# A change to a kernel

A Trainium2 kernel in raw Bass. Each change is traced through the code before it is run; then its result is given, and at the end why.

## The inputs

From the reference program:

~~~python
D_MODEL = 1024
BATCH = 1
SEQ = 256
DEPTH = 1
N_MEM = 256
SC_WIDTH = D_MODEL
SC_KERNEL = 3
CF_WIDTH = D_MODEL
CF_KERNEL = 31
XA_HEADS = 4
XA_HEAD_DIM = D_MODEL // XA_HEADS
PEER_HEADS = 8
PEER_NKEYS = 128
PEER_TOPK = 16
PEER_QDIM = 256
PEER_HALF = PEER_QDIM // 2
PEER_EXPERTS = PEER_NKEYS * PEER_NKEYS
PEER_CHUNK = 128
IN_COLS = 3 * SC_WIDTH + 2 * CF_WIDTH + 2 * D_MODEL
EPS = 1e-6
N_HEADS_A = 8
N_KV_A = 2
HEAD_DIM_A = 64
WINDOW = 128
BLOCK = 128
N_HEADS_B = 8
QK_NOPE = 64
QK_ROPE = 32
V_DIM_B = 64
Q_LORA = 256
KV_LORA = 128
ROPE_THETA = 10000.0
D_FF = 4 * D_MODEL
WIDTH_A = N_HEADS_A * HEAD_DIM_A
WIDTH_B = N_HEADS_B * V_DIM_B
KV_WIDTH_A = N_KV_A * HEAD_DIM_A
Q_HEAD_B = QK_NOPE + QK_ROPE
KV_HEAD_B = QK_NOPE + V_DIM_B
SPLITS = (D_MODEL, D_MODEL, WIDTH_A, KV_WIDTH_A, KV_WIDTH_A, Q_LORA, KV_LORA, QK_ROPE)
D_IN = int(sum(SPLITS))
SPLIT_IDX = tuple(int(i) for i in np.cumsum(SPLITS)[:-1])
_drawn_inputs = setup_inputs
def setup_inputs(seed=0):
    out = dict(first_inputs(seed))
    for name, value in second_inputs(seed + 1).items():
        if name != "x":
            out[name + "_2"] = value
    return out
def setup_inputs(seed=0):
    import zlib
    import numpy as np
    out = dict(_drawn_inputs(seed))
    spreads = {}
    factors = {'cf_b_pw1': 2.769,
     'cf_ln_g': 2.745,
     'cf_ln_b': 2.704,
     'norm_xa_g': 5.932,
     'norm_mem_g': 4.809,
     'q_a_norm_2': 7.439,
     'kv_a_norm_2': 4.657,
     'post_norm_mix_2': 3.743,
     'pre_norm_mlp_2': 12.825,
     'post_norm_mlp_2': 16.539,
     'sinks_2': 5.993}
    for name, (base, spread) in spreads.items():
        noise = np.random.default_rng([zlib.crc32(name.encode()), seed]).standard_normal(out[name].shape)
        drawn = base * np.exp(spread * noise) if base else spread * noise
        out[name] = __import__('jax').numpy.asarray(drawn.astype(out[name].dtype))
    for name, factor in factors.items():
        out[name] = (out[name] * factor).astype(out[name].dtype)
    return out
~~~

## The kernel

This version passes the check below. Parts that the changes do not touch are left out, as marked.

~~~python
from contextlib import ExitStack
import concourse.bass as bass
from concourse import mybir
F32, F32R, BF16 = mybir.dt.float32, mybir.dt.float32r, mybir.dt.bfloat16
I32, U32 = mybir.dt.int32, mybir.dt.uint32
ALU = mybir.AluOpType
ACT = mybir.ActivationFunctionType
AX = mybir.AxisListType.X
P = 128
SEQ = 256
D = 1024
DT = D // P
NC = SEQ // P
# ... lines 14 to 16 left out
PH, NKEYS, TOPK = 8, 128, 16
HA, HDA, KVA = 8, 64, 2
HB, NOPE, ROPE = 8, 64, 32
# ... lines 20 to 23 left out
PAIRS = PH // 2
SEEN = 3 * P
ROWS_EARLY, ROWS_LATE = 5, 11
GROUP = 4
DIAGS = 8
# ... lines 29 to 56 left out
def plan():
    p, split = [], {}
    def add(weight, blocks, name, per, engine, first=0):
        for n, b in enumerate(blocks):
            p.append((weight, b, [(name, first + n * per + j) for j in range(per)], engine))
    def other(name, n, engine, first=0):
        p.append((None, 0, [(name, first + i) for i in range(n)], engine))
# ... lines 64 to 80 left out
    for b in range(PH):
# ... lines 82 to 96 left out
    split["qb", HB - 1] = "w_q_b_2", 0
    for i in range(HA + HB + 3):
# ... lines 99 to 102 left out
        elif i == 1:
            p.append(("w_kv_b_2", 0, [("kn", h) for h in range(HB)], "dve"))
        elif i == 2:
            other("vb", 4, "act")
        elif i == 3:
            other("krot", 1, "dve")
            p.append(("w_q_b_2", 0, [("qb", h) for h in range(HB // 2)], "act"))
        elif i == 4:
            other("qb", HB // 2, "act", HB // 2)
# ... lines 112 to 131 left out
LOADS = [(weight, b) for weight, b, _, _ in PLAN if weight]
# ... lines 133 to 135 left out
LOAD_OF = {tile: LOAD_AT[weight, b] for weight, b, tiles, _ in PLAN if weight for tile in tiles}
# ... lines 137 to 148 left out
QUERIES = range(BEFORE_GATHERS - PH + 1, BEFORE_GATHERS + 1)
# ... lines 150 to 174 left out
NORMS = [("mix", 8), ("mem", 8), ("ln_mean", 8), ("ln_var", 8), ("xa", 8), ("peer", 8), ("post_mix", 8), ("mlp", 8)]
# ... lines 176 to 178 left out
NORMED = {}
# ... lines 180 to 184 left out
SPLITS = {"h1": (8, 0, 0, None), "mem": (8, 1, 0, None), "sc": (8, 0, 0, ("gcf", 7)), "pw": (8, 1, 0, ("k", 7)),
# ... lines 186 to 205 left out
UNITS = [("x", h) for h in range(XH)] + [("a", h) for h in range(HA)] + [("b", h) for h in range(HB)]
PV_TILES = {"a": "apv", "b": "bpv"}
U2 = NC * SEQ
def two_blocks(nc, T):
    ctx = ExitStack()
    with ctx:
# ... lines 212 to 215 left out
        W = DT * SEQ
# ... lines 217 to 221 left out
        h_norm = sb("h_norm", W)
# ... lines 223 to 240 left out
        probs = sb("probs", 2 * U2)
        probs_t = squares[:, 0:2 * U2]
        pos_i = cos_t[:].bitcast(I32)
        row_max = sb("row_max", 2 * NC)
        neg_max = sb("neg_max", 2 * NC)
        row_sum = sb("row_sum", 2 * NC)
        sink_e = sb("sink_e", 2 * NC)
        row_all = sb("row_all", 2 * NC)
        row_inv = sb("row_inv", 2 * NC)
        def shared(*tensors):
            with ExitStack() as scope:
                return [scope.enter_context(nc.sbuf_tensor(name, [P, words], dt)) for name, words, dt in tensors]
        K2 = 2 * TOPK
        sb("row_pad", 64)
        (rows_late,) = shared(("rows_late", ROWS_LATE * 2 * D, F32))
        raw = sb("raw", RING * SLOT)
        w_hi = sb("w_hi", RING * SLOT, F32R)
# ... lines 258 to 269 stand in the diff
        (sig, cf_in, cx_in, c_buf, cf_acc, gate_sc, gate_cf) = shared(
            ("sig", W, F32),
            ("cf_in", DT * CFW, F32),
            ("cx_in", DT * CXW, F32),
            ("c_buf", W, F32),
# ... lines 275 to 281 stand in the diff
        def x_half(c, half):
            return x_res[:].rearrange("p (t s) -> p t s", t=DT)[:, 4 * half:4 * half + 4, c * P:(c + 1) * P]
        def x_piece(c, k):
            return x_res[:, k * SEQ + c * P:k * SEQ + (c + 1) * P]
        def h_piece(c, k):
            return squares[:, c * D + k * P:c * D + (k + 1) * P]
        def h_tile(k):
            return squares[:].rearrange("p (c t s) -> p t c s", c=NC, t=DT)[:, k]
        def by_chunk(tile):
            return tile.rearrange("p (c s) -> p c s", c=NC)
        def expert_rows(k):
            if k < ROWS_EARLY:
                return rows_early[:, k * 2 * D:(k + 1) * 2 * D]
            at = LATE_PLACES[k - ROWS_EARLY]
            return rows_late[:, at * 2 * D:(at + 1) * 2 * D]
        (gate_a, gate_b, q_a, k_a, v_a, c_q, c_kv, k_r, q_b, k_b, v_b, o_a, alibi) = shared(
            ("gate_a", W, F32), ("gate_b", W, F32), ("q_a", 4 * SEQ, F32), ("k_a", KVA * SEQ, F32),
            ("v_a", NC * P, F32), ("c_q", 2 * SEQ, F32), ("c_kv", SEQ, F32), ("k_r", SEQ, F32),
            ("q_b", HB * SEQ, F32), ("k_b", HB * SEQ, F32), ("v_b", NC * D, F32), ("o_a", 4 * SEQ, F32),
            ("alibi", 2 * U2, F32))
        lora_squares, seen_t = h_norm[:, 0:2 * U2], h_norm[:, 2 * U2:]
        def seen(buf, u):
            return buf[:, (u % 2) * U2:(u % 2) * U2 + SEEN]
        SEEN_BY = (slice(0, P), slice(P, SEEN))
        o_b = q_a
        gain_row, x_tok, y_gained = probs, h_norm, squares
        sum_col, half_col, y_root, y_rstd = row_max, neg_max, row_sum, row_inv
        (hid_hi, hid_lo, hid) = shared(("hid_hi", FH * SEQ, F32R), ("hid_lo", FH * SEQ, F32R), ("hid", 4 * SEQ, F32))
        x_hi.append(hid_hi)
        x_lo.append(hid_lo)
        psum = [ctx.enter_context(nc.psum_tensor(f"bank{i}", [P, 512], F32)) for i in range(8)]
        ACC = psum[0:4]
        STAT, SCORE, TRANS = psum[4], psum[5:7], (psum[7], psum[4])
        Y_ACC = [psum[5:7], (psum[4], psum[7])]
        DOWN_ACC = [psum[5:7], (psum[7], psum[4])]
        H_STAT, X_STAT = psum[5], psum[6]
        RSTD_HALVES = [psum[7][:, SEQ + c * P:SEQ + (c + 1) * P] for c in range(NC)]
# ... lines 319 to 387 left out
        query_landed = [sem(f"query_landed{i}") for i in range(PH - RING)]
        first_known = sem("first_known")
        experts_known = sem("experts_known")
        staged = sem("staged")
        rows_landed = [sem(f"rows_landed{i}") for i in range(TOPK)]
# ... lines 393 to 437 left out
        def whole(i):
# ... lines 439 to 441 left out
            return rows_late[:, LATE_PLACES[at] * 2 * D:LATE_PLACES[at] * 2 * D + words]
# ... lines 443 to 447 left out
        def _(sp):
            for half in range(2):
                tiles = slice(half * DT // 2, (half + 1) * DT // 2)
                sp.dma_start(x_res[:].rearrange("p (t s) -> p t s", t=DT)[:, tiles],
                             T["x_t"].rearrange("(t p) s -> p t s", p=P)[:, tiles]).then_inc(x_landed[half], 16)
            def load(i):
                name, b = LOADS[i]
                if i - RING in PLAIN:
                    sp.wait_ge(acc_ready, LAST_TILE[i - RING] + 1)
                elif i >= RING and i - RING not in WHOLE:
                    engine, n = LO_BY[i - RING]
                    sp.wait_ge(w_lo_ready[engine], n)
                elif i - RING in WHOLE:
                    sp.wait_ge(acc_ready, LAST_TILE[OCCUPANT[slots_of(i)[0]]] + 1)
                sp.dma_start(ring(raw, i), T[name][b]).then_inc(raw_landed[i % RING], 16)
            def load_whole(i):
                name, b = LOADS[i]
                n, at = i - WHOLE[0], WHOLE_SLOT[i]
# ... lines 466 to 471 stand in the diff
            sp.dma_start(ident, T["consts"][:, 0:P]).then_inc(ident_landed, 16)
            load(0)
            load(1)
            sp.dma_start(const[:, P:], T["consts"][:, P:]).then_inc(const_landed, 16)
            load(2)
            sp.dma_start(mem_raw.rearrange("p (t s) -> p t s", t=DT),
                         T["mem_t"].rearrange("(t p) s -> p t s", p=P)).then_inc(mem_landed, 16)
            sp.dma_start(pos_i, T["positions_2"].to_broadcast([P, SEQ])).then_inc(pos_landed, 16)
            sp.dma_start(pos_ci[:], T["positions_col"]).then_inc(pos_landed, 16)
            sp.dma_start(subkeys[:].rearrange("p (a n) -> p a n", a=2), T["subkeys_t"].rearrange("a c n -> c a n")).then_inc(subkeys_landed, 16)
            for i in range(RING, QUERIES[RING]):
                load(i)
            for n in range(RING, PH):
                user = ("q", 7) if n < RING + 2 else ("xo", 3) if n < PH - 1 else ("xo", 5)
                sp.wait_ge(acc_ready, TILE_AT[user] + 1)
                sp.dma_start(query_weights(n), T["w_peer_q"][n]).then_inc(query_landed[n - RING], 16)
            for i in WHOLE:
                load_whole(i)
            for i in range(WHOLE.stop, len(LOADS)):
                if i == LOAD_OF["up", 0]:
                    sp.wait_ge(acc_ready, TILE_AT["oa", 0] + 1)
                    sp.dma_start(gain_row[:, 0:D], T["post_gain"].to_broadcast([P, D])).then_inc(gain_landed, 16)
                load(i)
            for n in range(2 * NC):
                c, half = divmod(n, 2)
                sp.wait_ge(out_ready, n + 1)
                sp.dma_start(T["out"][c * P:(c + 1) * P, half * 512:(half + 1) * 512],
                             ct(x_tok, n, 512)).then_inc(out_stored, 16)
            sp.wait_ge(out_stored, 2 * NC * 16)
        @block.gpsimd
        def _(pool):
            g = nc.gpsimd
            g.memset(mean_d[:], 1.0 / D).then_inc(filled, 1)
            g.memset(zeros[:], 0.0).then_inc(filled, 1)
            g.memset(cf_in[:].rearrange("p (t s) -> p t s", t=DT)[:, :, 0:CFK - 1], 0.0).then_inc(filled, 1)
            g.memset(cx_in[:].rearrange("p (t s) -> p t s", t=DT)[:, :, 0:SCK - 1], 0.0).then_inc(filled, 1)
            g.memset(eps_squared[:], EPS * EPS).then_inc(filled, 1)
            g.memset(eps[:], EPS).then_inc(filled, 1)
            n_lo = [0]
            def subtract_to(last):
                while n_lo[0] <= min(last, len(LOADS) - 1):
                    if n_lo[0] not in WHOLE and n_lo[0] not in PLAIN and LO_BY[n_lo[0]][0] == "pool":
# ... lines 514 to 524 stand in the diff
                            pool.wait_ge(acc_ready, LAST_TILE[QUERIES[n]] + 1)
                    else:
                        pool.wait_ge(rows_free, head * TOPK + (k + 1 - TOPK + DIAGS))
                        pool.sem_inc(slot_seen, 1)
                    g.indirect_dma_start(out=expert_rows(k), out_offset=None, in_=T["peer_uv"],
# ... lines 530 to 542 stand in the diff
                    pool.wait_ge(s_front, u - 1)
                g.tensor_scalar(seen(alibi, u), dist[:], -float(2.0 ** (-(h + 1.0) * 8.0 / HA)), None,
                                ALU.mult).then_inc(alibi_scaled, 1)
                pool.wait_ge(alibi_scaled, u - XH + 1)
                g.tensor_tensor(seen(alibi, u), seen(alibi, u), k_of("band"), ALU.add).then_inc(alibi_ready, 1)
            subtract_to(len(LOADS))
        @block.tensor
        def _(pe):
            tile = [0]
            def open_tile(name, i):
                t = tile[0]
                assert TILE_AT[name, i] == t, (name, i, t)
                if t >= 4:
                    engine, n = FREE_ORDER[t - 4]
# ... lines 557 to 568 left out
            def linear_whole(name, which, wname, b, cols, lo=0, rows=P):
                w = whole_slot(wname, b)
                for j, i in enumerate(which):
# ... lines 572 to 578 left out
            def linear_plain(name, which, i, norm_name):
# ... lines 580 to 586 left out
                outs = [open_tile(name, n) for n in which]
                for k in range(DT):
                    pe.wait_ge(normed, NORMED[norm_name] - DT + k + 1)
                    for j, out in enumerate(outs):
                        at = k * 256 + j * P
                        mm = nc.tensor.matmul(out[:, 0:SEQ], w[:, at:at + P], ct(h_norm, k),
# ... lines 593 to 595 left out
            def halves(x, k, cols=slice(0, SEQ)):
                _, pair, first, _ = SPLITS[x]
                pe.wait_ge(x_lo_ready, split_count(x, k))
                at = k % FH if x == "hid" else first + k
                return ct(x_hi[pair], at)[:, cols], ct(x_lo[pair], at)[:, cols]
            def three(out, stationary, moving, first, last):
                (s_hi, s_lo), (m_hi, m_lo) = stationary, moving
                nc.tensor.matmul(out, s_hi, m_hi, start=first, stop=False)
                nc.tensor.matmul(out, s_hi, m_lo, start=False, stop=False)
                return nc.tensor.matmul(out, s_lo, m_hi, start=False, stop=last)
            def linear(name, which, wname, b, x, kt, cols, lo=0, rows=P, first_k=0):
                w = slot(wname, b)
                for j, i in enumerate(which):
# ... lines 609 to 614 left out
            def linear_wide(name, which, wname, b, x, beside=lambda k: None):
                outs = []
                for j, i in enumerate(which):
# ... lines 618 to 665 left out
            def attend_memory():
                for i in range(XH + 3):
# ... lines 668 to 675 left out
                    if 2 <= i < XH + 2:
# ... lines 677 to 680 left out
                        for m in range(2):
                            for c in range(NC):
                                mm = nc.tensor.transpose(ct(TRANS[u % 2], m * NC + c, P),
                                                         ct(probs, u % 2, U2)[:, c * SEQ + m * P:c * SEQ + (m + 1) * P], ident)
                        mm.then_inc(pt_ready, 1)
                    if i >= 3:
# ... lines 687 to 689 left out
                        for d in range(2):
                            for m in range(2):
                                at = m * D + u * XHD + d * P
                                mm = nc.tensor.matmul(ct(out, d), v_mem[:, at:at + P], ct(ct(probs_t, u % 2, U2), m),
                                                      start=(m == 0), stop=(m == 1))
                        mm.then_inc(acc_ready, 1)
            def scores(u):
# ... lines 697 to 701 left out
                if kind == "a":
                    r = slice(HDA * (h % 2), HDA * (h % 2) + HDA)
                    q, k = ct(q_a, h // 2)[r, :], ct(k_a, h // 4)[r, :]
                else:
                    q, k = ct(q_b, h)[0:QHB, :], ct(k_b, h)[0:QHB, :]
# ... lines 707 to 716 left out
            def sum_values(u):
# ... lines 718 to 721 left out
                if kind == "a":
                    r = slice(HDA * (h % 2), HDA * (h % 2) + HDA)
                    values, row, at, width = v_a, P, (h // 4) * HDA, HDA
                else:
                    r = slice(NOPE * (h % 2), NOPE * (h % 2) + NOPE)
                    values, row, at, width = v_b, D, h * KVHB + NOPE, NOPE
# ... lines 728 to 753 left out
            for b in range(4):
                for name, first in (("c", 4), ("x", 8), ("b", 0)):
                    linear(name, range(2 * b, 2 * b + 2), "w_in", first + b, "h1", DT, 256)
            for name, first in (("gsc", 20), ("gcf", 24)):
                for b in range(4):
                    linear(name, range(2 * b, 2 * b + 2), "w_in", first + b, "h1", DT, 256)
            for b in range(4):
                w = slot("w_kv", 4 + b)
                for c in range(NC):
                    out = open_tile("v", NC * b + c)
                    for k in range(DT):
                        mm = three(out[:, 0:256], halves("mem", k, slice(c * P, (c + 1) * P)),
# ... lines 766 to 786 left out
            def queries(n):
                linear_plain("pq", range(2 * n, 2 * n + 2), QUERIES[n], "peer")
            def key_scores(name, i, c, first, n):
                wait_drained(pe, "pq", first + n - 1)
                out = open_tile(name, i)
                for j in range(n):
                    mm = nc.tensor.matmul(out[:, j * P:(j + 1) * P], ct(q_peer, (first + j) % 8)[:, c * P:(c + 1) * P],
# ... lines 794 to 800 left out
                for c in range(NC):
                    key_scores("score", NC * pair + c, c, 4 * pair, 4)
            queries(0)
            head_scores(0)
            queries(1)
            queries(2)
            head_scores(1)
            for n in range(4):
                c, half = divmod(n, 2)
                out = open_tile("htok", n)
                for j in range(4):
                    mm = nc.tensor.transpose(out[:, j * P:(j + 1) * P],
                                             ct(h_norm, 4 * half + j)[:, c * P:(c + 1) * P], ident)
                mm.then_inc(acc_ready, 1)
# ... lines 815 to 822 stand in the diff
                                          start=start, stop=not start)
                return mm
            def add_rows(c, j, ks=range(TOPK), last=False):
                for k in ks:
                    pe.wait_ge(diag_ready, j * TOPK + (k + 1))
                    for t in range(DT):
                        mm = nc.tensor.matmul(ct(Y_ACC[c][t // 4], t % 4, P),
                                              expert_rows(k)[:, D + t * P:D + (t + 1) * P], ct(diag, k % DIAGS, P),
                                              start=False, stop=last and k == TOPK - 1 and t % 4 == 3)
                        if last and k == TOPK - 1 and t == DT // 2 - 1:
                            mm.then_inc(y_ready, 1)
                    mm.then_inc(y_ready if last and k == TOPK - 1 else rows_free, 1)
            def x_stats(c):
                pe.wait_ge(gains_spread, DT)
                for k in range(DT):
                    pe.wait_ge(x_squared, 2 * c + 1 + k // 4)
                    mm = nc.tensor.matmul(H_STAT[:, 0:P], ct(square_gains, k, P), h_piece(c, k),
                                          start=(k == 0), stop=(k == DT - 1))
                mm.then_inc(x_stat, 1)
                for k in range(DT):
                    mm = nc.tensor.matmul(X_STAT[:, 0:P], mean_d[:], h_piece(c, k), start=(k == 0), stop=(k == DT - 1))
# ... lines 844 to 850 stand in the diff
            with pe.Fori(1, PH) as j:
                add_rows(0, j)
            bracket(0, False).then_inc(y_ready, 2)
            bracket(1, True)
            add_rows(1, PH)
            add_rows(1, PH + 1)
            x_stats(0)
            with pe.Fori(PH + 2, 2 * PH - 1) as j:
                add_rows(1, j)
            add_rows(1, 2 * PH - 1, last=True)
            pe.wait_ge(x_rooted, 2)
            x_stats(1)
            rot = k_of("rot")[NOPE:QHB, 0:QHB]
            def lora_stat(name, kt, first):
                out = open_tile(name, 0)
                for k in range(kt):
                    pe.wait_ge(lora_squared, first + k + 1)
                    mm = nc.tensor.matmul(out[:, 0:SEQ], mean_d[:], ct(lora_squares, first + k),
                                          start=(k == 0), stop=(k == kt - 1))
                mm.then_inc(acc_ready, 1)
            def latent_keys():
                w = whole_slot("w_kv_b_2", 0)
                pe.wait_ge(lora_normed, 1)
                for h in range(HB):
                    out = open_tile("kn", h)
                    nc.tensor.matmul(out[0:NOPE, 0:SEQ], w[:, h * KVHB:h * KVHB + NOPE], c_kv[:],
                                     start=True, stop=True).then_inc(acc_ready, 1)
            def latent_values():
                w = whole_slot("w_kv_b_2", 0)
                for c in range(NC):
                    for part in range(2):
                        out = open_tile("vb", 2 * c + part)
                        nc.tensor.matmul(out[:, :], c_kv[:, c * P:(c + 1) * P], w[:, part * 512:(part + 1) * 512],
                                         start=True, stop=True).then_inc(acc_ready, 1)
            def latent_queries(heads):
                w = whole_slot("w_q_b_2", 0)
                for h in heads:
                    out = open_tile("qb", h)
                    for k in range(2):
                        pe.wait_ge(lora_normed, 2 + k)
                        at = k * HB * QHB + h * QHB
                        mm = nc.tensor.matmul(out[0:QHB, 0:SEQ], w[:, at:at + QHB], ct(c_q, k),
                                              start=(k == 0), stop=(k == 1))
                    mm.then_inc(acc_ready, 1)
            def beside_attention(i):
# ... lines 896 to 901 left out
                elif i == 3:
                    wait_drained(pe, "kr", 0)
                    out = open_tile("krot", 0)
                    nc.tensor.matmul(out[0:QHB, 0:SEQ], rot, k_r[NOPE:QHB, :], start=True, stop=True).then_inc(acc_ready, 1)
                    latent_queries(range(HB // 2))
                elif i == 4:
                    latent_queries(range(HB // 2, HB))
                    wait_drained(pe, "kn", HB - 1)
                elif i in ROTATED:
                    for h in (ROTATED[i], ROTATED[i] + 1):
                        out = open_tile("qrot", h)
                        wait_drained(pe, "qb", h)
                        nc.tensor.matmul(out[0:QHB, 0:SEQ], rot, ct(q_b, h)[NOPE:QHB, :],
# ... lines 915 to 932 left out
            for i in range(HA + HB + 3):
                u = XH + i
                if i < HA + HB:
# ... lines 936 to 941 left out
                    elif i >= HA:
                        if i == HA:
                            pe.wait_ge(rope_ready, 2 + HB)
                        wait_drained(pe, "qrot", i - HA)
                    scores(u)
                if 2 <= i < HA + HB + 2:
# ... lines 948 to 959 left out
            def down(f, c, half, last=False):
                w = slot("w_down_2", f // 2)
                at = f % 2 * D + half * 512
                return three(DOWN_ACC[c][half][:, :], halves("hid", f, slice(c * P, (c + 1) * P)),
# ... lines 964 to 988 left out
        def _(act):
# ... lines 990 to 998 left out
            def split_hi(x, k, ready, src, **scale):
                _, pair, first, reader = SPLITS[x]
# ... lines 1001 to 1003 left out
                s.activation(ct(x_hi[pair], first + k), src, ACT.Copy, **scale).then_inc(x_hi_ready, 1)
# ... lines 1005 to 1022 left out
            def normed_tile(norm_name):
                first = NORMED[norm_name] - dict(NORMS)[norm_name]
                return lambda k: act.wait_ge(normed, first + k + 1)
# ... lines 1026 to 1037 left out
            def drain(name, i, out, func=ACT.Copy, width=SEQ, bias=None, rows=slice(0, P)):
# ... lines 1039 to 1042 left out
            def softmax_memory():
                for i in range(XH + 1):
# ... lines 1045 to 1052 left out
                    if i >= 1:
# ... lines 1054 to 1057 left out
                        s.activation(ct(probs_t, u % 2, U2), TRANS[u % 2][:, :], ACT.Copy).then_inc(pt_copied, 1)
# ... lines 1059 to 1087 left out
            split_all("h1", normed_tile("mix"), h_norm)
# ... lines 1089 to 1108 left out
            for b in range(4):
                for c in range(NC):
                    i = NC * b + c
                    drain("v", i, v_mem[:, c * D + b * 256:c * D + (b + 1) * 256], width=256)
# ... lines 1113 to 1149 left out
            def exp_gates(p):
                act.wait_ge(gates_in, p + 1)
                at = gates[:, bass.ds(p * K2, K2)]
                s.activation(at, at, ACT.Exp).then_inc(gates_exp, 1)
            def drain_queries(*which):
                for b in which:
                    for i in (2 * b, 2 * b + 1):
                        drain("pq", i, ct(q_peer, i % 8))
# ... lines 1158 to 1160 left out
            def drain_scores(pair):
                for c in range(NC):
                    drain("score", NC * pair + c, ct(scores, c * PAIRS + pair, 512), width=512)
            drain_queries(0)
            drain_head_scores(0)
            drain_queries(1, 2)
            drain_head_scores(1)
            for i in range(4):
                drain("htok", i, h_tok[:, i * 512:(i + 1) * 512], width=512)
            drain_queries(3)
            act.wait_ge(rope_arg, 2)
            s.activation(sin_t[NOPE:QHB, :], sin_t[NOPE:QHB, :], ACT.Sin).then_inc(rope_ready, 1)
            s.activation(cos_t[NOPE:QHB, :], cos_t[NOPE:QHB, :], ACT.Sin).then_inc(rope_ready, 1)
            exp_gates(0)
# ... lines 1175 to 1181 stand in the diff
                    act.wait_ge(dotted, g_ * TOPK + hi)
                    s.activation(gel[:, lo:hi], pre[:, side * TOPK + lo:side * TOPK + hi], ACT.Gelu).then_inc(gelu_done, 1)
                    act.wait_ge(weight_ready, g_ * (TOPK // GROUP) + (q + 1))
                    for k in range(lo, hi):
                        act.wait_ge(rows_free, g_ * TOPK + (k + 1))
                        s.activation(ct(diag, k % DIAGS, P), ident, ACT.Copy,
                                     scale=weight[:, side * TOPK + k:side * TOPK + k + 1]).then_inc(diag_ready, 1)
            def square_x(c):
                for half in range(2):
                    act.wait_ge(y_added, 2 * c + half + 1)
                    s.activation(squares[:, c * D + half * 512:c * D + (half + 1) * 512].rearrange("p (t s) -> p t s", t=4),
                                 x_half(c, half), ACT.Square).then_inc(x_squared, 1)
            def root_of_h(c):
                act.wait_ge(x_stat, 2 * c + 1)
                if c:
                    act.wait_ge(residual_scaled, DT)
                s.activation(pos_row[:, 0:P], H_STAT[:, 0:P], ACT.Sqrt, bias=eps_squared[:, 0:1]).then_inc(x_rooted, 1)
# ... lines 1199 to 1205 stand in the diff
            exp_gates(1)
            head(1, 1)
            with act.Fori(1, PAIRS) as p:
                head(p * 2, 0)
                exp_gates(p + 1)
                head(p * 2 + 1, 1)
            head(PH, 0)
            exp_gates(PAIRS + 1)
            square_x(0)
            head(PH + 1, 1)
            root_of_h(0)
            root_of_x(0)
            with act.Fori(PAIRS + 1, NC * PAIRS - 1) as p:
                head(p * 2, 0)
                exp_gates(p + 1)
                head(p * 2 + 1, 1)
            head(NC * PH - 2, 0)
            head(NC * PH - 1, 1, LAST_GROUPS)
# ... lines 1224 to 1227 left out
            def square_lora(name, n, first, latent):
                wait_drained(act, name, n)
                s.activation(ct(lora_squares, first + n), ct(latent, n), ACT.Square).then_inc(lora_squared, 1)
# ... lines 1231 to 1233 left out
            drain("ckv", 0, c_kv[:])
            square_lora("ckv", 0, 0, c_kv)
            wait_tile(act, "kr", 0)
            s.activation(k_r[NOPE:QHB, :], acc("kr", 0)[0:ROPE, :], ACT.Copy).then_inc(acc_freed["act"], 1)
            for i in range(2):
                drain("cq", i, ct(c_q, i))
                square_lora("cq", i, 1, c_q)
            root_of_lora("kv_square", 1)
            wait_tile(act, "ka", 0)
            for kv in range(KVA):
                for half in range(2):
                    ins = s.activation(ct(k_a, kv)[half * HDA:(half + 1) * HDA, :],
# ... lines 1246 to 1248 left out
            for i in range(NC):
                drain("va", i, v_a[:, i * P:(i + 1) * P], width=P)
            act.wait_ge(lora_normed, 1)
            root_of_lora("q_square", 2)
            for i in range(2):
                drain("qa", i, ct(q_a, i))
            def beside_attention(i):
                if i == 0:
                    for n in range(2, 4):
                        drain("qa", n, ct(q_a, n))
                elif i == 2:
                    for c in range(NC):
                        for half in range(2):
                            drain("vb", 2 * c + half, v_b[:, c * D + half * 512:c * D + (half + 1) * 512], width=512)
                elif i in (3, 4):
                    for h in range(HB // 2 * (i - 3), HB // 2 * (i - 2)):
                        wait_tile(act, "qb", h)
                        s.activation(ct(q_b, h)[0:QHB, :], acc("qb", h)[0:QHB, :], ACT.Copy).then_inc(acc_freed["act"], 1)
                    if i == 4:
                        wait_drained(act, "krot", 0)
                        for h in range(HB):
                            s.activation(ct(k_b, h)[NOPE:QHB, :], k_r[NOPE:QHB, :], ACT.Copy).then_inc(rope_ready, 1)
                for t in GATE_TILES.get(i, ()):
                    name, n = gate_tile(t)
                    drain(name, n, ct((gate_a, gate_b)[t // DT], n))
                if i == 13:
                    split_all("oa", drained_tile("apv", lambda k: 2 * k + 1), o_a)
                if i in (15, 16):
                    round_to(LOAD_OF["oa", 0] + i - 15)
                elif i == 17:
                    open_gates("ga", gate_a)
# ... lines 1280 to 1284 left out
            for i in range(HA + HB + 3):
                u = XH + i
                if i < HA + HB:
                    exponents(u)
                if 1 <= i <= HA + HB:
                    normalise(u - 1)
                if 2 <= i < HA + HB + 2:
# ... lines 1292 to 1295 left out
            open_gates("gb", gate_b)
# ... lines 1297 to 1299 left out
            for i in range(8):
                split_hi("wo", i, lambda k: act.wait_ge(merged, DT + k + 1), ct(gate_a, i))
                if i == 4:
                    round_to(LOAD_OF["wo", 2])
            for i in range(8):
                drain("wo", i, ct(h_norm, i))
                square_tile("post_mix", i, drained_tile("wo"), h_norm)
# ... lines 1307 to 1322 left out
            for c in range(NC):
# ... lines 1324 to 1327 left out
                s.activation(half_col[:, c:c + 1], sum_col[:, 2 * c:2 * c + 1], ACT.Identity, bias=eps[:, 0:1],
                             scale=1.0 / D).then_inc(half_scaled, 1)
# ... lines 1330 to 1334 left out
                s.activation(y_root[:, c:c + 1], sum_col[:, 2 * c + 1:2 * c + 2], ACT.Sqrt, bias=half_col[:, c:c + 1],
                             scale=1.0 / D).then_inc(y_rooted, 1)
        @block.vector
        def _(dve):
# ... lines 1339 to 1366 left out
            def split_lo(x, k, src, gain=None):
                _, pair, first, reader = SPLITS[x]
# ... lines 1369 to 1371 left out
                out, hi = ct(x_lo[pair], first + k), ct(x_hi[pair], first + k).bitcast(F32)
# ... lines 1373 to 1398 left out
            norm("mix", x_res, "norm_mix_g", h_norm)
            split_all("h1", h_norm)
# ... lines 1401 to 1416 left out
            r = slice(NOPE, QHB)
# ... lines 1418 to 1478 left out
            def gate_short(which):
                for i in which:
# ... lines 1481 to 1528 left out
            def softmax_memory():
                for i in range(XH + 3):
                    if i < XH:
                        both = slice(NC * (i % 2), NC * (i % 2) + NC)
# ... lines 1533 to 1536 left out
                    if 1 <= i <= XH:
                        u = i - 1
                        both = slice(NC * (u % 2), NC * (u % 2) + NC)
                        dve.wait_ge(s_exp, NC * (u + 1))
                        link(w_.reciprocal(row_inv[:, both], row_sum[:, both]))
                        p_u = ct(probs, u % 2, U2).rearrange("p (c s) -> p c s", c=NC)
# ... lines 1543 to 1546 left out
            def front(u):
                kind, h = UNITS[u]
                both = slice(NC * (u % 2), NC * (u % 2) + NC)
# ... lines 1550 to 1553 left out
                if kind == "a":
                    dve.wait_ge(alibi_ready, u - XH + 1)
                    scale, bias = HDA ** -0.5, seen(alibi, u)
# ... lines 1557 to 1567 left out
            def inverse_sums(u):
                kind, h = UNITS[u]
                both = slice(NC * (u % 2), NC * (u % 2) + NC)
# ... lines 1571 to 1577 left out
            def take_values(u):
# ... lines 1579 to 1581 left out
                r = slice(HDA * (h % 2), HDA * (h % 2) + HDA)
                freed(w_.tensor_copy(ct((o_a, o_b)[kind == "b"], h // 2)[r, :], acc(name, h)[r, :]))
# ... lines 1584 to 1587 left out
            norm("peer", x_res, "norm_peer_g", h_norm)
# ... lines 1589 to 1614 left out
            def choose_head(h):
                own = slice(h * TOPK, (h + 1) * TOPK)
# ... lines 1617 to 1632 left out
                both = slice(2 * h * TOPK, (2 * h + 2) * TOPK)
# ... lines 1634 to 1653 left out
                w_.tensor_copy(expert[:, own], part_f[:, own]).then_inc((first_known, experts_known)[h], 1)
# ... lines 1655 to 1658 left out
            def choose(p, links_made):
                step, made = chain(links_made)
                wait_drained(dve, "score", NC if isinstance(p, int) else NC * PAIRS - 1)
                step(w_.tensor_copy(cand[:], scores[:, bass.ds(p * (4 * NKEYS), 4 * NKEYS)]))
                for first in (0, 2):
                    top16([(ct(cand, j, NKEYS), top_work[j % 2][:, 0:NKEYS], ct(top_v, j, TOPK), ct(top_i, j, TOPK))
                           for j in (first, first + 1)], step)
# ... lines 1666 to 1687 left out
                w_.tensor_copy(expert[:, bass.ds(p * K2, K2)], part_f[:]).then_inc(experts_known, 1)
                fv = fin_v[:].rearrange("p (h k) -> p h k", h=2)
                gp = gates[:, bass.ds(p * K2, K2)].rearrange("p (h k) -> p h k", h=2)
# ... lines 1691 to 1694 left out
            def finish(p):
                step, _ = chain(p * (choose_links[0] + FINISH_LINKS) if choose_links else 0)
                gp = gates[:, bass.ds(p * K2, K2)].rearrange("p (h k) -> p h k", h=2)
                dve.wait_ge(experts_known, p + 1)
                dve.wait_ge(gates_exp, p + 1)
                step(w_.tensor_reduce(gsum[:, 0:2], gp, AX, ALU.add))
                step(w_.reciprocal(gsum[:, 2:4], gsum[:, 0:2]))
                step(w_.tensor_tensor(gp, gp, gsum[:, 2:4].unsqueeze(2).to_broadcast([P, 2, TOPK]), ALU.mult))
                yield
            def rope_angles():
# ... lines 1705 to 1712 left out
                r = slice(NOPE, QHB)
# ... lines 1714 to 1734 left out
            def products(g_, c, side, pieces=(), last=False, choose_at=None):
                pieces = iter(pieces)
                def weigh(q, lo, hi):
                    dve.wait_ge(gelu_done, g_ * (TOPK // GROUP) + (q + 1))
                    w_.tensor_tensor(weight[:, side * TOPK + lo:side * TOPK + hi], gel[:, lo:hi],
                                     gates[:, bass.ds(g_ * TOPK + lo, hi - lo)], ALU.mult).then_inc(weight_ready, 1)
                for k in range(TOPK):
                    dve.wait_ge(rows_landed[k], g_ * 16 + 16)
                    row = expert_rows(k)[:, 0:D]
                    w_.scalar_tensor_tensor(out=row, in0=row, scalar=1.0, in1=h_tok[:, c * D:(c + 1) * D],
                                            op0=ALU.mult, op1=ALU.mult,
                                            accum_out=pre[:, side * TOPK + k:side * TOPK + k + 1]).then_inc(dotted, 1)
                    if last:
                        for q, (lo, hi) in enumerate(LAST_GROUPS):
                            if k == hi - 1:
# ... lines 1750 to 1760 stand in the diff
                if not last:
                    weigh(TOPK // GROUP - 1, TOPK - GROUP, TOPK)
            def take_y(c):
                for half in range(2):
                    dve.wait_ge(y_ready, 2 * c + half + 1)
                    tok = done(w_.tensor_tensor(x_half(c, half), Y_ACC[c][half][:, :].rearrange("p (t s) -> p t s", t=4),
                                                x_half(c, half), ALU.add), y_added)
                dve.wait_ge(*tok)
            def spread_gains():
                final, mix = v("final_norm_g", 0, DT), v("pre_norm_mix_2", 0, DT)
                link(w_.tensor_tensor(gain_h[:], final, mix, ALU.mult))
                link(w_.tensor_tensor(gain_square[:], final, final, ALU.mult))
                link(w_.tensor_scalar(gain_square[:], gain_square[:], EPS, 1.0 / D, ALU.add, ALU.mult))
                for k in range(DT):
                    w_.tensor_scalar(ct(square_gains, k, P), zeros[:], gain_square[:, k:k + 1], None,
# ... lines 1776 to 1794 left out
            products(0, 0, 0, choose_next(0), choose_at=5)
# ... lines 1796 to 1799 left out
            products(PH, 1, 0, choose_next(PAIRS))
            take_y(0)
            products(PH + 1, 1, 1)
# ... lines 1803 to 1806 left out
            products(NC * PH - 2, 1, 0, finish(NC * PAIRS - 1))
            products(NC * PH - 1, 1, 1, last=True)
# ... lines 1809 to 1825 left out
            norm_lora("kv_square", 1, "kv_a_norm_2", c_kv)
            norm_lora("q_square", 2, "q_a_norm_2", c_q)
            def beside_attention(i):
                if i == 1:
                    for h in range(HB):
                        wait_tile(dve, "kn", h)
                        freed(w_.tensor_copy(ct(k_b, h)[0:NOPE, :], acc("kn", h)[0:NOPE, :]))
                elif i == 3:
                    dve.wait_ge(rope_ready, 2)
                    rotate("krot", 0, k_r[r, :])
                elif i in ROTATED:
                    for h in (ROTATED[i], ROTATED[i] + 1):
                        rotate("qrot", h, ct(q_b, h)[r, :])
                if i == 13:
                    wait_drained(dve, "apv", HA - 1)
                    split_all("oa", o_a)
# ... lines 1842 to 1847 left out
            for i in range(HA + HB + 3):
                u = XH + i
                if i < HA + HB:
                    front(u)
                if 1 <= i <= HA + HB:
# ... lines 1853 to 1856 left out
            wait_drained(dve, "bpv", HB - 1)
            split_all("ob", o_b)
            for i in range(8):
                wait_tile(dve, "oa", i)
                dve.wait_ge(gates_open, 1 + i // 4)
                freed(w_.tensor_tensor(ct(gate_a, i), acc("oa", i), ct(gate_a, i), ALU.mult))
# ... lines 1863 to 1865 left out
            for i in range(8):
                wait_tile(dve, "ob", i)
                dve.wait_ge(gates_open, 3 + i // 4)
                dve.wait_ge(*freed(w_.tensor_tensor(ct(gate_b, i), acc("ob", i), ct(gate_b, i), ALU.mult)))
                link(w_.tensor_tensor(ct(gate_a, i), ct(gate_a, i), ct(gate_b, i), ALU.add), merged)
                if i:
                    split_lo("wo", i - 1, ct(gate_a, i - 1))
                else:
                    subtract_to(LOAD_OF["wo", 0])
            split_lo("wo", 7, ct(gate_a, 7))
# ... lines 1876 to 1879 left out
            def post_norm(name, gain, scaled_for=None):
                by = rstd_of(name)
                for i in range(DT + 1):
                    if i < DT:
                        tok = done(w_.scalar_tensor_tensor(out=ct(h_norm, i), in0=ct(h_norm, i), scalar=v(gain, i),
# ... lines 1885 to 1887 left out
                    if i:
                        dve.wait_ge(*last)
                        added = done(w_.tensor_tensor(ct(x_res, i - 1), ct(x_res, i - 1), ct(h_norm, i - 1), ALU.add),
# ... lines 1891 to 1953 left out
def kernel(**inputs):
# ... lines 1955 to 1959 left out
    arrays = {
# ... lines 1961 to 1964 left out
        "post_gain": a["post_norm_mlp_2"].reshape(1, D),
# ... lines 1966 to 1978 left out
    for name, cols, rows in (("w_in", 256, D), ("w_kv", 256, D), ("sc_w_out", 256, D), ("cf_w_pw2", 256, D),
                             ("w_mix_out", 256, D), ("w_q", 256, D), ("w_xo", 256, D), ("w_peer_q", 256, D),
                             ("w_o_a_2", 512, 512), ("w_o_b_2", 512, 512), ("w_out_2", 256, D), ("w_up_2", 256, D),
                             ("w_down_2", D, 2 * P), ("w_q_b_2", HB * QHB, 2 * P), ("w_kv_b_2", HB * KVHB, P)):
# ... lines 1983 to 1989 left out
    T["out"] = nc.dram_tensor("out_dram", (SEQ, D), F32, kind="ExternalOutput").ap()
# ... lines 1991 to 1993 left out
~~~

## The check

Each version is built for the chip and then run in the instruction-level simulator with its race detector on. The run must end, and the outputs must be finite and agree with the reference within bounds. A version can fail by a data race, a semaphore race, a deadlock, NaN or inf, wrong values, a read of memory that it has not written, or a refusal by the build. The simulator fills memory that was never written with NaN and refuses most reads of bytes that still belong to an earlier tile.

## Change 1, to the kernel above

~~~diff
--- before.py
+++ after.py
@@ -258,12 +258,12 @@
         w_lo = sb("w_lo", RING * SLOT, F32R)
         x_hi_b, x_lo_b = sb("x_hi_b", W, F32R), sb("x_lo_b", W, F32R)
         (rows_early, scores, q_peer, cand, top_v, top_i, top_f, fin_v, fin_i, part_i, part_f, pick, expert, gates,
-         gsum, stage, pre, gel, weight) = shared(
+         gsum, stage, pre, gel, weight, diag) = shared(
             ("rows_early", ROWS_EARLY * 2 * D, F32), ("scores", NC * PAIRS * 4 * NKEYS, F32), ("q_peer", 8 * SEQ, F32),
             ("cand", 4 * NKEYS, F32), ("top_v", 2 * K2, F32), ("top_i", 2 * K2, U32), ("top_f", 2 * K2, F32),
             ("fin_v", K2, F32), ("fin_i", K2, U32), ("part_i", K2, U32), ("part_f", K2, F32), ("pick", 2 * K2, F32),
             ("expert", NC * P, U32), ("gates", NC * P, F32), ("gsum", 4, F32), ("stage", 2 * TOPK, U32),
-            ("pre", 2 * TOPK, F32), ("gel", TOPK, F32), ("weight", 2 * TOPK, F32))
+            ("pre", 2 * TOPK, F32), ("gel", TOPK, F32), ("weight", 2 * TOPK, F32), ("diag", DIAGS * P, F32))
         (spare,) = shared(("spare", 2 * SLOT, F32))
         x_hi = [sb("x_hi_a", W, F32R), x_hi_b]
         x_lo = [sb("x_lo_a", W, F32R), x_lo_b]
@@ -275,7 +275,7 @@
             ("cf_acc", W, F32), ("gate_sc", W, F32), ("gate_cf", W, F32))
         k_mem, v_mem, q_x, o_x, mem_raw = cf_in[:, 0:W], cx_in[:, 0:NC * D], c_buf, sig, cf_acc
         h_tok = squares
-        square_gains, diag = h_norm[:, 0:D], h_norm[:, D:D + DIAGS * P]
+        square_gains = h_norm[:, 0:D]
         onehot = probs[:].bitcast(BF16)[:, 0:2 * TOPK * TOPK]
         top_work = [turns, root_buf]
         stages = [stage[:, i * TOPK:(i + 1) * TOPK] for i in range(2)]
@@ -466,6 +466,8 @@
                 if WHOLE_USE[i] > 1:
                     sp.wait_ge(acc_ready, LAST_TILE[WHOLE[at]] + 1)
                 else:
+                    if n == 0:
+                        sp.wait_ge(rows_landed[TOPK - 1], NC * PH * 16)
                     sp.wait_ge(rows_free, NC * PH * TOPK - TOPK + DIAGS + ROWS_EARLY + min(max(n + 1, RING), SLOTS - 2))
                 sp.dma_start(whole(i), T[name][b]).then_inc(whole_landed[at], 16)
             sp.dma_start(vec[:], T["vecs"]).then_inc(vec_landed, 16)
@@ -514,11 +516,11 @@
                         w_lo_split(pool, g, n_lo[0])
                     n_lo[0] += 1
             subtract_to(BEFORE_GATHERS)
-            def gathers(head, stage_at, first=False):
-                if not first:
-                    g.tensor_copy(stage_at, expert[:, bass.ds(head * TOPK, TOPK)]).then_inc(staged, 1)
-                    pool.wait_ge(staged, head)
-                for k in range(TOPK):
+            def stage_head(head, stage_at):
+                g.tensor_copy(stage_at, expert[:, bass.ds(head * TOPK, TOPK)]).then_inc(staged, 1)
+                pool.wait_ge(staged, head)
+            def gathers(head, stage_at, ks=range(TOPK), first=False):
+                for k in ks:
                     if first:
                         if k >= ROWS_EARLY and LATE_PLACES[k - ROWS_EARLY] in QUERY_HOMES:
                             n = QUERY_HOMES.index(LATE_PLACES[k - ROWS_EARLY])
@@ -530,13 +532,18 @@
                                          in_offset=bass.IndirectOffsetOnAxis(ap=stage_at[:, k:k + 1], axis=0),
                                          ).then_inc(rows_landed[k], 16)
             pool.wait_ge(first_known, 1)
-            gathers(0, expert, first=True)
+            gathers(0, expert, range(TOPK - 2), first=True)
             pool.wait_ge(experts_known, 1)
-            gathers(1, stages[1])
+            stage_head(1, stages[1])
+            for n in range(2):
+                gathers(1, stages[1], range(n * GROUP, (n + 1) * GROUP))
+                gathers(0, expert, [TOPK - 2 + n], first=True)
+            gathers(1, stages[1], range(2 * GROUP, TOPK))
             with pool.Fori(1, NC * PAIRS) as p:
                 pool.wait_ge(experts_known, p + 1)
-                gathers(p * 2, stages[0])
-                gathers(p * 2 + 1, stages[1])
+                for side in range(2):
+                    stage_head(p * 2 + side, stages[side])
+                    gathers(p * 2 + side, stages[side])
             for u in range(XH, XH + HA):
                 _, h = UNITS[u]
                 if u >= XH + 2:
@@ -815,8 +822,7 @@
             queries(3)
             queries(4)
             pair_scores(1)
-            for n in range(5, PH):
-                queries(n)
+            queries(PH - 3)
             def bracket(c, start):
                 for half in range(2):
                     mm = nc.tensor.matmul(Y_ACC[c][half][:, :], zeros[:], const[:, 0:512],
@@ -844,7 +850,10 @@
                 mm.then_inc(x_stat, 1)
             pe.sem_inc(rows_free, DIAGS)
             bracket(0, True)
-            add_rows(0, 0, range(TOPK - GROUP))
+            for n in range(3):
+                add_rows(0, 0, range(n * GROUP, (n + 1) * GROUP))
+                if n < 2:
+                    queries(PH - 2 + n)
             for pair in range(2, PAIRS):
                 pair_scores(pair)
             add_rows(0, 0, range(TOPK - GROUP, TOPK))
@@ -1175,7 +1184,6 @@
             drain_queries(4)
             drain_scores(1)
             s.activation(sink_e[:, 0:1], eps[:, 0:1], ACT.Gelu)
-            drain_queries(5, 6, 7)
             QUARTERS = [(at, at + GROUP) for at in range(0, TOPK, GROUP)]
             def head(g_, side, groups=QUARTERS, which=slice(None)):
                 for q, (lo, hi) in [*enumerate(groups)][which]:
@@ -1199,7 +1207,9 @@
             def root_of_x(c):
                 act.wait_ge(x_stat, 2 * c + 2)
                 s.activation(pos_row[:, P:2 * P], X_STAT[:, 0:P], ACT.Sqrt, bias=eps[:, 0:1]).then_inc(x_rooted, 1)
-            head(0, 0, which=slice(0, 3))
+            for n in range(3):
+                head(0, 0, which=slice(n, n + 1))
+                drain_queries(PH - 3 + n)
             for pair in range(2, PAIRS):
                 drain_scores(pair)
             head(0, 0, which=slice(3, 4))
@@ -1750,11 +1760,12 @@
                                 weigh(q, lo, hi)
                         continue
                     if k == choose_at:
+                        weigh(0, 0, GROUP)
                         for _ in pieces:
                             pass
                     if k >= 3 and k % 2:
                         next(pieces, None)
-                    if k >= GROUP and k % GROUP == 1:
+                    if k >= GROUP and k % GROUP == 1 and k != choose_at:
                         weigh(k // GROUP - 1, k // GROUP * GROUP - GROUP, k // GROUP * GROUP)
                 for _ in pieces:
                     pass
~~~

### Trace

1. The diff, hunk by hunk.
 - a: `diag` (DIAGS * P = 1024 words) becomes the last member of the `rows_early … weight` group.
 - b: `diag` leaves `h_norm[:, D:]`; `square_gains` stays in `h_norm[:, 0:D]`.
 - c: `load_whole` gains a wait on `rows_landed[TOPK - 1]` for n == 0.
 - d: `gathers` is split into `stage_head` and `gathers(…, ks)`.
 - e: head 0's rows 14 and 15 are gathered between groups of head 1; the loop stages and then gathers each side.
 - f, g: on the PE, `queries(6)` and `queries(7)` move between groups of `add_rows(0, 0)`.
 - h, i: on ACT, the drains of 5, 6, 7 move between groups of `head(0, 0)`.
 - j: in `products`, `weigh(0, 0, GROUP)` runs before the pieces at `choose_at`.

2. Hunk j: does `weigh(0)` at k = 5 read gates that are not yet normalised? `finish(p)` starts its links at `p * (choose_links[0] + FINISH_LINKS) if choose_links else 0`. That makes `finish(0)` come before `choose(1)`. It yields once, at its end, so `next(pieces, None)` at k = 3 runs all of it. `weigh(0)` at k = 5 follows, and the guard `k != choose_at` stops a second weigh there. The body of `choose_next` is left out, but the link arithmetic settles the order.

3. Hunks f to i, deadlock by hand. Tiles run pq8, pq9, score2, score3, pq10, pq11, pq12 and so on, over four ACC banks.
 - `queries(6)` needs score2 and score3 freed; ACT drains them before `head(0, 0)`.
 - Rows 0..3 need diags of group 0: dotted 4, and weight 1 from DVE at k = 5. Rows 0..5 are among the 14 gathered first.
 - `queries(7)` needs pq10 and pq11 freed, which ACT does after group 0.
 - Group 1 needs `weigh(1)` at k = 9, and group 2 needs `weigh(2)` at k = 13. Row 13 is the last of the first 14.
 - Diag k = 8 needs rows_free 9, that is 8 plus row 0 added.
 Only group 3 needs rows 14 and 15. No cycle appears, provided the omitted LATE_PLACES puts the homes of queries 6 and 7 on rows 14 and 15; that definition is not printed.

4. Hunk e on the Pool. Head 1, row k waits rows_free 16 + k + 1 − 16 + 8 = k + 9, so row k of head 0 has been added. Rows 0..3 of head 1 follow PE group 0. Row 14 of head 0 can wait for `queries(6)`, which comes right after that group. Rows 4..7 follow PE group 1, and row 15 can wait for `queries(7)`. Head 1's rows 14 and 15 are issued only once head 0's have been added (the `rows_free` wait), so each `rows_landed[k]` rises in head order. `stage_head` keeps the copy, increment and wait together: staged 1, then 2, 3 in the loop. This order holds.

5. Hunk c: 16 heads at 16 each give 256 = NC * PH * 16, the final value of `rows_landed[15]`. The gathers do not depend on these SP loads. The wait is met.

6. Hunk b: `queries(6)` and `queries(7)` read all of `h_norm`, and `diag` is no longer in it. `square_gains` is written by `spread_gains`, whose call is in omitted lines, so it is left open.

7. Hunk a: which bytes does the new `diag` take? `shared` enters its tensors in a local ExitStack that closes on return, so the next allocation starts again at the same base. The sizes agree with this scheme: rows_late has 11 * 2048 = 22528 words. Words from the base of `rows_early`:
 - rows_early 10240, scores to 14336, q_peer to 16384, cand to 16896;
 - top_v, top_i, top_f to 17088; fin_v, fin_i, part_i, part_f to 17216; pick to 17280;
 - expert and gates to 17792, gsum to 17796, stage to 17828, pre to 17860, gel to 17876, weight to 17908.
 `diag` is therefore 17908..18932, or a few words later with padding. Slot s is at 17908 + 128 s.

8. The later group starts at the same base after `x_hi_a` and `x_lo_a` (2048 each), so at 4096. gate_a ends at 6144, gate_b 8192, q_a 9216, k_a 9728, v_a 9984, c_q 10496, c_kv 10752, k_r 11008, q_b 13056, k_b 15104, v_b 17152, o_a 18176. `alibi` is 18176..19200. Before the change the routing group ended at 17908, below `alibi`. Now `diag` overlaps it by about 756 words. Total space does not grow, since 19200 was already reached.

9. Who writes `alibi`, and when? The Pool does, directly after the gather loop: `g.tensor_scalar(seen(alibi, u), dist[:], …)`. Its only preceding wait is `if u >= XH + 2: pool.wait_ge(s_front, u - 1)`, so u = XH and u = XH + 1 have none. XH is 4 by XA_HEADS, so u = 4 writes alibi[0:384] = 18176..18560, which is diag slots 2 to 5. u = 5 writes alibi[512:896] = 18688..19072, which is slots 6 and 7. If XH were odd, the two halves would swap and both still be written.

10. Does the last gather's wait order these writes after the diag uses? Head 15, row 15 waits rows_free 15 * 16 + (16 − 16 + 8) = 248. With the initial 8, that is 240 rows, exactly heads 0 to 14. Head 15's 16 rows need not have been added. ACT's diag k for head 15 waits rows_free 240 + k + 1, so diags 0..7 may be written at that value, and 8..15 come later still. The Pool only issues the gather and does not wait for it to land, so its next instructions can write slots 2..7 while ACT writes them and the PE reads them in `add_rows(1, 2 * PH - 1, last=True)`.

11. Could another wait close this? `alibi_scaled` counts the Pool's own instruction. The `alibi` writes need only `dist` and the constants. The new `rows_landed` wait is on SP and does not hold the Pool. The Trainium skill's overview says the engines run in parallel and synchronise only through semaphores, and that unsynced access to the same memory is a real hazard. No printed semaphore joins head 15's diag uses to the Pool.

12. Weighing: the reordered queries, gathers and weighs hold on the printed lines. The new home of `diag` lies under `alibi`, which the Pool fills for two units with no wait while head 15 is still in progress. The race detector should report Pool writes against ACT writes and PE reads of those words. Damaged diags or a damaged bias could also give wrong values, but the unordered access is met first. The forecast is a data race.

Verdict before the run: it fails with a data race (chance of passing: 6 in 100).

### Result

The version read memory that it had not written, or went out of bounds.

~~~text
RuntimeError: Attempt to read data for sbuf tensor alibi (id: 85) accessed memory that's potentially conflicting with
  - diag (line 252, 
~~~

## Trying a fix

Steps 8 to 11 found this: the refused read is of `alibi`, where `diag` lies since the change; the message is cut after `diag (line 252,`. The Pool must wait for `y_ready` 4, since row 15 of head 15 raises no `rows_free`.

~~~diff
--- before.py
+++ after.py
@@ -545,4 +545,5 @@
                     stage_head(p * 2 + side, stages[side])
                     gathers(p * 2 + side, stages[side])
+            pool.wait_ge(y_ready, 2 * NC)
             for u in range(XH, XH + HA):
                 _, h = UNITS[u]
~~~

`y_ready` gets 2 from `bracket(0, False)` and 2 within the very last row, so 4 means that the PE has read every diag, each after its ACT write. The PE needs nothing from the Pool past the gathers to get there, so no deadlock should follow, and no space is added. The remaining risk is `square_gains`, whose `spread_gains` call is left out and might meet the later `queries(7)`. A call after `products(0, …)` would be ordered, so passing is likely. Chance of passing: 84 in 100.

The patched version passed the check.

The run confirms that ordering the Pool after head 15 is enough; it was not run on a chip. The patch cures the fault. "The Pool must wait for `y_ready` 4" is too strong: a home for `diag` clear of `alibi` would also do. It gives up any overlap of the first two units' `alibi` work with head 15's last rows. The forecast's `spread_gains` order rests on left-out lines, and no run tested it alone.

## Why change 1 failed

The rule comes from the check: most reads of bytes that still belong to an earlier tile are refused. Before the change `diag` was in `h_norm` and the routing group ended below `alibi`, so the Pool's unwaited writes for its first two units met no live bytes. A chip could compute wrong values too: the Trainium skill's overview calls unsynced access to shared memory a real hazard.

The trace in hindsight. Steps 7 to 11 reach the true pair, and their words, slots and the 248 recount correctly. Step 12 goes wrong: "the unordered access is met first" and "The race detector should report" assume, without checking, that the detector fires before the ownership check.

Step 9 quotes only the write, `g.tensor_scalar(seen(alibi, u), dist[:], …)`, and step 11 mentions the Pool's instruction only as a counter. Neither follows the next compute line, `g.tensor_tensor(seen(alibi, u), seen(alibi, u), k_of("band"), ALU.add)`, which reads the same bytes back. If ACT's head 15 writes fall between the two, that read meets bytes of `diag`; if they fall later, the read in DVE's `front`, which the trace also leaves out, can meet them. That was visible before the run and pointed to a refused read, though the missing order is the same fault.

To carry over. When a buffer is appended to a group that shares its region with a later group, compute both extents and, where they overlap, check that each first write by the later group is ordered after the old buffer's last use. If it does not, look for a read of the new tensor after an old write: this checker may refuse that read rather than name a race.
